# A change to a kernel

A Trainium2 kernel in Tile. Each change is traced through the code before it is run; then its result is given, and at the end why.

## The inputs

From the reference program:

~~~python
D_MODEL = 1024
BATCH = 1
SEQ = 512
DEPTH = 1
SG_WIDTH = 512
SG_GROUPS = 8
SG_GROUP_DIM = SG_WIDTH // SG_GROUPS
CHUNK = 128
CV_WIDTH = 512
CV_KERNEL = 31
SB_HEADS = 8
SB_HEAD_DIM = 64
SB_WIDTH = SB_HEADS * SB_HEAD_DIM
Q_BLOCK = 128
N_BRANCH = 3
D_FF = 2816
FFN_KERNEL = 3
IN_COLS = 2 * SG_WIDTH + 2 * CV_WIDTH + 3 * SB_WIDTH + N_BRANCH * D_MODEL
EPS = 1e-6
D_RNN = 1024
N_RNN_BLOCKS = 8
RNN_BLOCK = D_RNN // N_RNN_BLOCKS
CONV_WIDTH = 4
LRU_C = 8.0
HEAD_DIM = 64
N_Q_HEADS = 16
N_KV_HEADS = 4
Q_PER_KV = N_Q_HEADS // N_KV_HEADS
D_ATTN = N_Q_HEADS * HEAD_DIM
D_KV = N_KV_HEADS * HEAD_DIM
WINDOW = 128
BLOCK = 128
ROPE_DIM = HEAD_DIM // 4
ROPE_THETA = 500000.0
NORM_EPS = 1e-6
OFF_RNN_X = 0
OFF_RNN_G = OFF_RNN_X + D_RNN
OFF_Q = OFF_RNN_G + D_RNN
OFF_K = OFF_Q + D_ATTN
OFF_V = OFF_K + D_KV
OFF_ATTN_G = OFF_V + D_KV
OFF_MERGE_R = OFF_ATTN_G + D_ATTN
OFF_MERGE_A = OFF_MERGE_R + D_MODEL
D_IN = OFF_MERGE_A + D_MODEL
_drawn_inputs = setup_inputs
def setup_inputs(seed=0):
    out = dict(first_inputs(seed))
    for name, value in second_inputs(seed + 1).items():
        if name != "x":
            out[name + "_2"] = value
    return out
def setup_inputs(seed=0):
    import zlib
    import numpy as np
    out = dict(_drawn_inputs(seed))
    spreads = {}
    factors = {'sg_ln_g': 4.952,
     'sg_ln_b': 4.713,
     'cv_ln_g': 2.93,
     'cv_ln_b': 3.515,
     'q_norm_g': 7.554,
     'k_norm_g': 7.9,
     'norm_g_2': 8.0,
     'conv_b_2': 5.558,
     'lru_b_a_2': 42.343,
     'lru_b_x_2': 35.286,
     'attn_sinks_2': 38.72,
     'final_norm_g_2': 8.086}
    for name, (base, spread) in spreads.items():
        noise = np.random.default_rng([zlib.crc32(name.encode()), seed]).standard_normal(out[name].shape)
        drawn = base * np.exp(spread * noise) if base else spread * noise
        out[name] = __import__('jax').numpy.asarray(drawn.astype(out[name].dtype))
    for name, factor in factors.items():
        out[name] = (out[name] * factor).astype(out[name].dtype)
    return out
~~~

## The kernel

This version passes the check below.

~~~python
from contextlib import ExitStack
import concourse.bass as bass
import concourse.tile as tile
from concourse import mybir
from concourse._compat import with_exitstack
from concourse.masks import make_identity
F32 = mybir.dt.float32
F32R = mybir.dt.float32r
BF16 = mybir.dt.bfloat16
AF = mybir.ActivationFunctionType
ALU = mybir.AluOpType
P = 128
T = 512
D = 1024
KT = D // P
NT = T // P
NFF = 22
EPS = 1e-6
NEG = -1e30
CONV_LATE = 1200
URGENT = 300
CH = 8
C_U, C_V, C_P, C_G = 0, 512, 1024, 1536
C_Q, C_K, C_VV, C_GATE = 2048, 2560, 3072, 3584
B_U, B_GR, B_Q, B_K, B_V, B_GA, B_MR, B_MA = 0, 1024, 2048, 3072, 3328, 3584, 4608, 5632
def _tile_cols(base, m):
    return list(range(base + m * P, base + (m + 1) * P))
def _head_perm(base, m):
    kvp, j = divmod(m, 4)
    h0, h1 = (2 * kvp) * 4 + j, (2 * kvp + 1) * 4 + j
    return [base + h0 * 64 + e for e in range(64)] + [base + h1 * 64 + e for e in range(64)]
def weight_plan():
    plan = []
    def rows(k):
        return list(range(k * P, (k + 1) * P))
    def add(name, ks, cols):
        for k in ks:
            plan.append((name, rows(k), cols))
    K8, K4 = range(8), range(4)
    for base in (C_V, C_VV):
        for k in K8:
            for m in range(4):
                add("w_in", [k], _tile_cols(base, m))
    for m in range(4):
        add("w_in", K8, _tile_cols(C_G, m))
        add("w_in", K8, _tile_cols(C_P, m))
    for base in (C_U, C_Q, C_K):
        for m in range(4):
            add("w_in", K8, _tile_cols(base, m))
    for br, nm in enumerate(("w_a_out", "w_b_out")):
        for m in range(8):
            add("w_in", K8, _tile_cols(C_GATE + br * D, m))
            add(nm, K4, _tile_cols(0, m))
        for m in range(8 if br == 0 else 0):
            add("w_in", K8, _tile_cols(C_GATE + 2 * D, m))
    for m in range(8):
        add("w_c_out", K4, _tile_cols(0, m))
    for m in range(8):
        add("w_out", K8, _tile_cols(0, m))
    for m in range(NFF):
        add("w_up", K8, _tile_cols(0, m))
        add("w_up", K8, _tile_cols(0, m + NFF))
    for m in range(8):
        add("w_down", range(NFF), _tile_cols(0, m))
    for k in K8:
        for m in range(2):
            add("w_in_2", [k], _tile_cols(B_V, m))
    for m in range(2):
        add("w_in_2", K8, _tile_cols(B_K, m))
    for base in (B_Q, B_GA):
        for m in range(8):
            add("w_in_2", K8, _head_perm(base, m))
    for m in range(9):
        if m < 8:
            add("w_in_2", K8, _tile_cols(B_U, m))
            add("w_in_2", K8, _tile_cols(B_GR, m))
        if m > 0:
            plan.append(("lru_w_a_2", m - 1, None))
            plan.append(("lru_w_x_2", m - 1, None))
    for m in range(8):
        add("w_in_2", K8, _tile_cols(B_MR, m))
        add("w_rnn_out_2", K8, _tile_cols(0, m))
    for m in range(8):
        add("w_in_2", K8, _tile_cols(B_MA, m))
        for k in K8:
            plan.append(("w_attn_out_2", _head_perm(0, k), _tile_cols(0, m)))
    for m in range(8):
        add("w_o_2", K8, _tile_cols(0, m))
    return plan
N_CHUNK = len(weight_plan()) // CH
_PRM = [
    ("ln1_g", 8), ("b_gate", 24), ("cv_w", 124), ("cv_b", 4), ("cv_ln_g", 4), ("cv_ln_b", 4),
    ("q_norm_g", 1), ("k_norm_g", 1), ("ln2_g", 8), ("ffn_conv_w", 132), ("ffn_conv_b", 44),
    ("norm_g_2", 8), ("conv_w_2", 32), ("conv_b_2", 8), ("lru_b_a_2", 8), ("lru_b_x_2", 8),
    ("lru_lambda_2", 8), ("final_norm_g_2", 8),
]
PO, _n = {}, 0
for _k, _c in _PRM:
    PO[_k] = _n
    _n += _c
N_PRM = _n
@with_exitstack
def tile_hybrid_two_block(ctx, tc, xT, wts, prm_d, row_d, sgw_d, rope_d, sink_d, out):
    nc = tc.nc
    V, A, G, PE = nc.vector, nc.scalar, nc.gpsimd, nc.tensor
    const = ctx.enter_context(tc.tile_pool(name="const", bufs=1))
    wp = ctx.enter_context(tc.tile_pool(name="wp", bufs=3))
    pm = ctx.enter_context(tc.tile_pool(name="pm", bufs=4, space=bass.MemoryType.PSUM))
    cnt = [0]
    def nm(s):
        cnt[0] += 1
        return f"{s}{cnt[0]}"
    def bank(tag="mm"):
        return pm.tile([P, 512], F32, tag=tag, name=nm(tag))
    raw, conv = {}, {}
    def w_load(c):
        if c < N_CHUNK and c not in raw:
            raw[c] = wp.tile([P, CH * P], F32, tag="raw", bufs=2, name=f"raw{c}")
            if c == 0:
                for q in (slice(0, 512), slice(512, 1024)):
                    nc.sync.dma_start(out=raw[c][:, q], in_=wts[c][:, q])
            else:
                nc.sync.dma_start(out=raw[c], in_=wts[c])
    def w_split(c):
        if c < N_CHUNK and c not in conv:
            w_load(c)
            if c < N_CHUNK - 5:
                h = wp.tile([P, CH * P], F32R, tag="wh", name=f"wh{c}")
                l = wp.tile([P, CH * P], F32R, tag="wl", name=f"wl{c}")
            else:
                g = grp()
                h, l = (g[:, q : q + 2].rearrange("p a b -> p (a b)") for q in (0, 2))
            step = 512 if c == 0 else CH * P
            for o in range(0, CH * P, step):
                A.copy(out=h[:, o : o + step], in_=raw[c][:, o : o + step])
                V.tensor_tensor(
                    out=l[:, o : o + step], in0=raw[c][:, o : o + step],
                    in1=h[:, o : o + step].bitcast(F32), op=ALU.subtract,
                )
            conv[c] = (h, l)
    wpos = [0]
    def take(n, width=P):
        res = []
        for _ in range(n * P // width):
            c, o = divmod(wpos[0], CH)
            if o == 0 or not res:
                for cc in range(c, c + 3):
                    w_split(cc)
                for cc in range(c, c + 5):
                    w_load(cc)
            h, l = conv[c]
            res.append((h[:, o * P : o * P + width], l[:, o * P : o * P + width]))
            wpos[0] += width // P
        return res
    lanes, clk = {"a": [], "b": []}, {"t": 0, "credit": 0.0, "rate": 1.0, "a": 2, "b": 1}
    def add_bg(gen, lane="a"):
        task = [gen, 0, lane]
        lanes[lane].append(task)
        return task
    def step(task):
        cost, delay = next(task[0], (0, None))
        if delay is None:
            lanes[task[2]].remove(task)
        else:
            task[1] = clk["t"] + delay
        clk["credit"] -= cost
    def tick():
        clk["t"] += 1
        clk["credit"] = min(clk["credit"] + clk["rate"], 2 * clk["rate"] + 1)
        while clk["credit"] > 0:
            todo = [x for k in lanes for x in lanes[k][: clk[k]] if x[1] <= clk["t"]]
            if not todo:
                break
            step(todo[0])
    def finish(*tasks):
        for task in tasks:
            while task in lanes[task[2]]:
                step(task)
    spool = ctx.enter_context(tc.tile_pool(name="sums", bufs=1))
    dp = ctx.enter_context(tc.tile_pool(name="dram", bufs=1, space=bass.MemoryType.DRAM))
    spill = [dp.tile([P, T], F32, name=f"spill{m}") for m in range(KT)]
    prm = const.tile([P, N_PRM], F32, name="prm")
    n0 = PO["b_gate"]
    A.dma_start(out=prm[:, 0:n0], in_=prm_d[:, 0:n0])
    onesD = const.tile([P, P], F32, name="onesD")
    V.memset(onesD, 1.0 / D)
    onesDr = const.tile([P, P], F32R, name="onesDr")
    V.tensor_copy(out=onesDr, in_=onesD)
    ident = const.tile([P, P], F32, name="ident")
    make_identity(nc, ident)
    identB = const.tile([P, P], BF16, name="identB")
    V.tensor_copy(out=identB, in_=ident)
    zero = const.tile([P, 1], F32, name="zero")
    V.memset(zero, 0.0)
    eps = const.tile([P, 8], F32, name="eps")
    for i in range(8):
        V.memset(eps[:, i : i + 1], (i + 1) * EPS)
    gp = ctx.enter_context(tc.tile_pool(name="gp", bufs=14))
    def grp(dt=F32R):
        return gp.tile([P, 4, T], dt, tag="g", name=nm("g"))
    class Area:
        def __init__(self, name, **bufs):
            self.es = ExitStack()
            self.pool = self.es.enter_context(tc.tile_pool(name=name, bufs=1, reuse_waits="tile"))
            self.bufs = bufs
        def tile(self, shape, dt=F32, tag="t"):
            return self.pool.tile(shape, dt, tag=tag, bufs=self.bufs[tag], name=nm(tag))
        def tmp(self, dt=F32):
            return self.tile([P, T], dt)
        def close(self):
            self.es.close()
    area = [None]
    def tmp(dt=F32):
        return area[0].tmp(dt)
    def urgent():
        return tc.high_priority(offset=URGENT)
    def pr(name, i=0):
        return prm[:, PO[name] + i : PO[name] + i + 1]
    def split(src, h, l, eng="a"):
        if eng == "a":
            A.copy(out=h, in_=src)
        else:
            V.tensor_copy(out=h, in_=src)
        V.tensor_tensor(out=l, in0=src, in1=h.bitcast(F32), op=ALU.subtract)
    def mm3(ps, l, r, start, stop):
        (lh, ll), (rh, rl) = l, r
        PE.matmul(ps, lhsT=lh, rhs=rh, start=start, stop=False)
        PE.matmul(ps, lhsT=lh, rhs=rl, start=False, stop=False)
        PE.matmul(ps, lhsT=ll, rhs=rh, start=False, stop=stop)
    def project(acts, n=None, tag="mm"):
        n = n or len(acts)
        ps = bank(tag)
        w = take(n)
        for k in range(n):
            mm3(ps, w[k], acts[k], k == 0, k == n - 1)
            if k % 4 == 3:
                tick()
        return ps
    def split_eps(src, h, l, times=1):
        A.activation(h, src, AF.Identity, bias=eps[:, times - 1 : times])
        V.scalar_tensor_tensor(
            out=l, in0=src, scalar=times * EPS, in1=h.bitcast(F32), op0=ALU.add, op1=ALU.subtract
        )
    def rsqrt(y, v, scale=1.0, tag="t"):
        A.activation(y, v, AF.Abs_reciprocal_sqrt, scale=scale)
        t = area[0].tile([P, v.shape[-1]], F32, tag)[0 : v.shape[0]]
        V.scalar_tensor_tensor(out=t, in0=y, scalar=-0.5 * scale, in1=y, op0=ALU.mult, op1=ALU.mult)
        V.tensor_tensor(out=t, in0=t, in1=v, op=ALU.mult)
        V.scalar_tensor_tensor(out=y, in0=t, scalar=1.5, in1=y, op0=ALU.add, op1=ALU.mult)
    def mean_sq(S, tok=False, tag="aux", times=8):
        n = S.shape[-1]
        sh, sl = tmp(F32R)[:, 0:n], tmp(F32R)[:, 0:n]
        if times:
            split_eps(S, sh, sl, times)
        else:
            split(S, sh, sl)
        ps = bank(tag)[:, 0:n]
        PE.matmul(ps, lhsT=onesDr, rhs=sh, start=True, stop=False)
        PE.matmul(ps, lhsT=onesDr, rhs=sl, start=False, stop=True)
        if not tok:
            return ps, None
        pt = bank(tag)
        for i in range(NT):
            c = slice(i * P, (i + 1) * P)
            PE.matmul(pt[:, 2 * i : 2 * i + 2], lhsT=sh[:, c], rhs=onesDr[:, 0:2], start=True, stop=False)
            PE.matmul(pt[:, 2 * i : 2 * i + 2], lhsT=sl[:, c], rhs=onesDr[:, 0:2], start=False, stop=True)
        return ps, pt
    def rms_r(ps):
        y = tmp()[:, 0 : ps.shape[-1]]
        rsqrt(y, ps)
        return y
    def rms_tok(pt):
        y = area[0].tile([P, 2 * NT], F32, "s")
        rsqrt(y, pt[:, 0 : 2 * NT], tag="s")
        return y
    def scaled_parts(x, g, h, l):
        A.activation(h, x, AF.Identity, scale=g)
        V.scalar_tensor_tensor(
            out=l, in0=x, scalar=g, in1=h.bitcast(F32), op0=ALU.mult, op1=ALU.subtract
        )
    def pieces(hs, ls):
        return [(hs[k // 4][:, k % 4], ls[k // 4][:, k % 4]) for k in range(4 * len(hs))]
    def split_all(srcs):
        res = pieces([grp() for _ in srcs], [grp() for _ in srcs])
        for k, (h, l) in enumerate(res):
            split(srcs[k // 4][:, k % 4], h, l)
        return res
    def accumulate_sq(S, x, first):
        if first:
            A.activation(S, x, AF.Square)
        else:
            sq = tmp()[:, 0 : x.shape[-1]]
            A.activation(sq, x, AF.Square)
            V.tensor_tensor(out=S, in0=S, in1=sq, op=ALU.add)
    area[0] = Area("b1", t=12, s=6, qk=2, B=3, stat=1, sel=1, selb=1, mneg=1, zeros=1)
    warm = tmp(BF16)
    V.memset(warm, 0.0)
    ps = bank("aux")
    for _ in range(12):
        PE.matmul(ps, lhsT=warm[:, 0:P], rhs=warm, start=True, stop=True)
    xs = [grp(F32), grp(F32)]
    for k in range(KT):
        nc.sync.dma_start(out=xs[k // 4][:, k % 4], in_=xT[k])
        if k < 2:
            w_load(k)
    nc.sync.dma_start(out=prm[:, n0:], in_=prm_d[:, n0:])
    xs = [xs[k // 4][:, k % 4] for k in range(KT)]
    xgH, xgL = [grp(), grp()], [grp(), grp()]
    xg = pieces(xgH, xgL)
    S = tmp()
    hH, hL = [grp(), grp()], [grp(), grp()]
    hh = pieces(hH, hL)
    vv = grp(F32)
    rt = {}
    def normed():
        ps, pt = mean_sq(S, tok=True)
        rt["tok"] = rms_tok(pt)
        R0 = rms_r(ps)
        for j in range(KT):
            hf = tmp()
            V.scalar_tensor_tensor(
                out=hf, in0=xs[j], scalar=pr("ln1_g", j), in1=R0, op0=ALU.mult, op1=ALU.mult
            )
            split(hf, *hh[j])
    for k in range(2):
        scaled_parts(xs[k], pr("ln1_g", k), *xg[k])
        accumulate_sq(S, xs[k], k == 0)
    pvs = []
    for which in range(2):
        pv = [bank(("mm", "aux")[which]) for _ in range(NT)]
        pvs.append(pv)
        for k in range(KT):
            (w,) = take(4, 512)
            for t in range(NT):
                c = slice(t * P, (t + 1) * P)
                mm3(pv[t], (xg[k][0][:, c], xg[k][1][:, c]), w, k == 0, k == KT - 1)
            if which == 0 and k + 2 < KT:
                scaled_parts(xs[k + 2], pr("ln1_g", k + 2), *xg[k + 2])
                accumulate_sq(S, xs[k + 2], False)
            if which == 0 and k == KT - 1:
                normed()
    sgw = grp(F32)[:, 0:2].rearrange("p a b -> p (a b)")
    nc.sync.dma_start(out=sgw, in_=sgw_d)
    row = grp(F32)[:, 0:3].rearrange("p a b -> p (a b)")
    nc.sync.dma_start(out=row, in_=row_d)
    st = area[0].tile([P, 4 * NT], F32, "stat")
    vs = grp(F32)
    for t in range(NT):
        A.activation(
            vs[:, t], pvs[0][t], AF.Gelu_apprx_tanh, scale=rt["tok"][:, 2 * t : 2 * t + 1],
            accum_out=st[:, t : t + 1],
        )
    for t in range(NT):
        r = rt["tok"][:, 2 * t : 2 * t + 1]
        A.activation(vv[:, t], pvs[1][t], AF.Identity, scale=r)
    def sg_norm():
        for g in range(8):
            c = slice(g * P, (g + 1) * P)
            G.affine_select(
                out=sgw[:, c], in_=sgw[:, c], compare_op=ALU.is_ge, fill=0.0, base=0,
                pattern=[[1, P]], channel_multiplier=-1,
            )
        V.tensor_scalar(out=st[:, 0:NT], in0=st[:, 0:NT], scalar1=1.0 / 512, scalar2=None, op0=ALU.mult)
        for t in range(NT):
            v = vs[:, t]
            V.tensor_scalar(out=v, in0=v, scalar1=st[:, t : t + 1], scalar2=None, op0=ALU.subtract)
            sq = tmp()
            A.activation(sq, v, AF.Square, accum_out=st[:, NT + t : NT + t + 1])
            yield 0.4, 0
        rs = st[:, 2 * NT : 3 * NT]
        V.tensor_scalar(
            out=st[:, NT : 2 * NT], in0=st[:, NT : 2 * NT], scalar1=1.0 / 512, scalar2=EPS, op0=ALU.mult, op1=ALU.add
        )
        rsqrt(rs, st[:, NT : 2 * NT], tag="s")
        yield 0.5, 0
        for t in range(NT):
            v = vs[:, t]
            V.scalar_tensor_tensor(
                out=v, in0=v, scalar=rs[:, t : t + 1], in1=row[:, 0:T], op0=ALU.mult, op1=ALU.mult
            )
            V.tensor_tensor(out=v, in0=v, in1=row[:, T : 2 * T], op=ALU.add)
            yield 1.3, 0
    norm_task = add_bg(sg_norm())
    cin, acc = grp(F32), grp(F32)
    def conv31(i):
        c, a = cin[:, i], acc[:, i]
        A.activation(a, c, AF.Identity, scale=pr("cv_w", 30 * 4 + i), bias=pr("cv_b", i))
        with tc.high_priority(offset=-CONV_LATE):
            for d in range(1, 31):
                V.scalar_tensor_tensor(
                    out=a[:, d:T], in0=c[:, 0 : T - d], scalar=pr("cv_w", (30 - d) * 4 + i), in1=a[:, d:T],
                    op0=ALU.mult, op1=ALU.add,
                )
    clk.update(rate=1.6)
    for i in range(4):
        ps = project(hh)
        sg = tmp()
        A.activation(sg, ps, AF.Sigmoid)
        ps = project(hh)
        V.tensor_tensor(out=cin[:, i], in0=sg, in1=ps, op=ALU.mult)
        conv31(i)
    us = grp(F32)
    for m in range(4):
        ps = project(hh)
        A.activation(us[:, m], ps, AF.Gelu_apprx_tanh)
    finish(norm_task)
    ya4 = grp(F32)
    def sg_mix():
        for m in range(4):
            ps = bank("aux")
            for c in range(NT):
                for e in range(2):
                    g = 2 * m + e
                    PE.matmul(
                        ps[e * 64 : e * 64 + 64, c * P : (c + 1) * P], lhsT=vs[:, c, g * 64 : g * 64 + 64],
                        rhs=sgw[:, g * P : (g + 1) * P], start=True, stop=True,
                    )
            ya = ya4[:, m].rearrange("p (c t) -> p c t", c=NT)
            bs = row[:, 2 * T + m * P : 2 * T + (m + 1) * P].unsqueeze(1).to_broadcast([P, NT, P])
            V.tensor_tensor(out=ya, in0=ps.rearrange("p (c t) -> p c t", c=NT), in1=bs, op=ALU.add)
            V.tensor_tensor(out=ya4[:, m], in0=ya4[:, m], in1=us[:, m], op=ALU.mult)
            yield 1.3, 1
    mix_task = add_bg(sg_mix())
    selD = tmp()
    V.memset(selD, 0.0)
    for j in range(4):
        V.memset(selD[0:64, 10 * j : 10 * j + 1], 1.0 / 64)
        V.memset(selD[64:128, 10 * j + 1 : 10 * j + 2], 1.0 / 64)
    sel = area[0].tile([P, 32], F32R, "sel")
    V.tensor_copy(out=sel, in_=selD[:, 0:32])
    selB = area[0].tile([64, 4, P], F32R, "selb")
    zeros = area[0].tile([P, T], F32, "zeros")
    V.memset(zeros, 0.0)
    selBf = tmp()
    V.memset(selBf, 0.0)
    for base in (0, 32):
        blk = selBf[base : base + 8]
        V.memset(blk, 1.0)
        blk = blk.rearrange("p (a b) -> p a b", a=4)
        G.affine_select(
            out=blk, in_=blk, compare_op=ALU.is_ge, fill=0.0, base=0, pattern=[[P, 4], [1, P]],
            channel_multiplier=-64,
        )
        G.affine_select(
            out=blk, in_=blk, compare_op=ALU.is_ge, fill=0.0, base=63, pattern=[[-P, 4], [-1, P]],
            channel_multiplier=64,
        )
    V.tensor_copy(out=selB, in_=selBf[0:64].rearrange("p (a b) -> p a b", a=4))
    mneg = tmp()
    V.memset(mneg[:, 0:P], NEG)
    G.affine_select(
        out=mneg[:, 0:P], in_=mneg[:, 0:P], compare_op=ALU.is_ge, fill=0.0, base=0,
        pattern=[[1, P]], channel_multiplier=-1,
    )
    mnegB = area[0].tile([P, P], BF16, "mneg")
    V.tensor_copy(out=mnegB, in_=mneg[:, 0:P])
    def qk_norm(f, gname, scale):
        parts = []
        for j in range(4):
            sq = tmp()
            A.activation(sq, f[:, j], AF.Square)
            sh, sl = tmp(F32R), tmp(F32R)
            split_eps(sq, sh, sl)
            parts.append((sh, sl))
            yield 0.6, 0
            if j % 2 == 1:
                yield 0, 2
                if j == 1:
                    pss = bank("aux")
                for i in (j - 1, j):
                    s8 = sel[:, 8 * i : 8 * i + 8]
                    PE.matmul(pss[0:8], lhsT=s8, rhs=parts[i][0], start=i == 0, stop=False)
                    PE.matmul(pss[0:8], lhsT=s8, rhs=parts[i][1], start=False, stop=i == 3)
        r2 = tmp(F32R)
        A.copy(out=r2[0:64], in_=zeros[0:64])
        with urgent():
            y = tmp()
            rsqrt(y[0:8], pss[0:8])
            if scale != 1.0:
                V.tensor_scalar(out=y[0:8], in0=y[0:8], scalar1=scale, scalar2=None, op0=ALU.mult)
            A.copy(out=r2[0:8], in_=y[0:8])
            V.tensor_tensor(out=r2[32:40], in0=y[0:8], in1=r2[0:8].bitcast(F32), op=ALU.subtract)
        yield 3.5, 5
        for j in range(4):
            ps = bank("aux")
            PE.matmul(ps, lhsT=selB[:, j], rhs=r2[0:64], start=True, stop=True)
            V.scalar_tensor_tensor(
                out=f[:, j], in0=f[:, j], scalar=pr(gname), in1=ps, op0=ALU.mult, op1=ALU.mult
            )
            yield 0.66, 0
    fq, fk = grp(F32), grp(F32)
    heads, ready = [], []
    def queue_heads():
        yield from qk_norm(fq, "q_norm_g", 0.125)
        while len(ready) < 2:
            yield 0, 1
        yield from qk_norm(fk, "k_norm_g", 1.0)
        heads.extend(add_bg(attention(m)) for m in range(4))
    for f in (fq, fk):
        for m in range(4):
            A.copy(out=f[:, m], in_=project(hh))
        ready.append(f)
        if f is fq:
            qk_task = add_bg(queue_heads())
    def high_low(f, r, o, g):
        A.copy(out=g[r], in_=f[r])
        V.tensor_tensor(out=g[o], in0=f[r], in1=g[r].bitcast(F32), op=ALU.subtract)
    def low_high(g, r, o, g2):
        A.copy(out=g2[o], in_=g[r].bitcast(F32))
        A.copy(out=g2[r], in_=g[o].bitcast(F32))
    yc = []
    offs = [0, 128, 384, 768]
    def attention(m):
        Bs = []
        for hf in range(2):
            r, o = slice(hf * 64, hf * 64 + 64), slice(64 - hf * 64, 128 - hf * 64)
            g = area[0].tile([P, 3, T], F32R, "qk")
            high_low(fq[:, m], r, o, g[:, 0])
            high_low(fk[:, m], r, o, g[:, 1])
            low_high(g[:, 1], r, o, g[:, 2])
            yield 1.2, 2 if m == 0 else 1
            Bt = area[0].tile([P, 1280], F32, "B")
            Bs.append(Bt)
            for i in (3, 2, 1, 0):
                cx = (i + 1) * P
                qs = slice(i * P, cx)
                ps = bank("aux")
                PE.matmul(ps[:, 0:cx], lhsT=g[:, 0, qs], rhs=g[:, 1, 0:cx], start=True, stop=False)
                PE.matmul(ps[:, 0:cx], lhsT=g[:, 0, qs], rhs=g[:, 2, 0:cx], start=False, stop=False)
                PE.matmul(ps[:, qs], lhsT=identB, rhs=mnegB, start=False, stop=True)
                F, R = tmp(), tmp()
                Bi = Bt[:, offs[i] : offs[i] + cx]
                A.activation(F[:, 0:cx], ps[:, 0:cx], AF.Sigmoid, scale=-1.0)
                A.activation(Bi, ps[:, 0:cx], AF.Sigmoid)
                V.tensor_tensor_scan(
                    out=R[:, 0:cx][:, ::-1], data0=F[:, 0:cx][:, ::-1], data1=zero.to_broadcast([P, cx]),
                    initial=1.0, op0=ALU.mult, op1=ALU.add,
                )
                V.tensor_tensor(out=Bi[:, 0 : cx - 1], in0=Bi[:, 0 : cx - 1], in1=R[:, 1:cx], op=ALU.mult)
                yield 0.2 + 0.27 * (i + 1), 0 if i else 1
        po = bank("aux")
        parts = {}
        def transposed(j):
            n = (NT - j) * P
            for e in range(2):
                ps = bank("aux")
                for i in range(j, NT):
                    PE.transpose(
                        ps[:, (i - j) * P : (i - j + 1) * P],
                        Bs[e][:, offs[i] + j * P : offs[i] + (j + 1) * P], ident,
                    )
                parts[j, e] = tmp()[:, 0:n]
                if e == 0:
                    A.copy(out=parts[j, e], in_=ps[:, 0:n])
                else:
                    V.tensor_copy(out=parts[j, e], in_=ps[:, 0:n])
        def weighted(j):
            for e in range(2):
                PE.matmul(
                    po[e * 64 : e * 64 + 64, j * P : T], lhsT=vv[:, j, m * P + e * 64 : m * P + e * 64 + 64],
                    rhs=parts[j, e], start=j == 0, stop=j == NT - 1,
                )
        for j in range(NT):
            transposed(j)
            yield 0.1 + 0.13 * (NT - j), 1
            if j > 0:
                weighted(j - 1)
        weighted(NT - 1)
        if not yc:
            yc.append(grp(F32))
        A.copy(out=yc[0][:, m], in_=po)
        yield 0, 0
    def cv_norm():
        def mean2(tiles, times):
            s = tmp()
            V.tensor_tensor(out=s, in0=tiles[0], in1=tiles[1], op=ALU.add)
            V.tensor_tensor(out=s, in0=s, in1=tiles[2], op=ALU.add)
            V.tensor_tensor(out=s, in0=s, in1=tiles[3], op=ALU.add)
            return mean_sq(s, times=times)[0]
        ts = [acc[:, i] for i in range(4)]
        ps = mean2(ts, 0)
        yield 2.4, 0
        for i in range(4):
            V.scalar_tensor_tensor(out=ts[i], in0=ps, scalar=-2.0, in1=ts[i], op0=ALU.mult, op1=ALU.add)
        sqs = []
        for i in range(4):
            sqs.append(tmp())
            A.activation(sqs[i], ts[i], AF.Square)
        yield 2.4, 0
        ps = mean2(sqs, 4)
        r = tmp()
        rsqrt(r, ps, 2.0)
        yield 4.8, 0
        for i in range(4):
            V.tensor_tensor(out=ts[i], in0=ts[i], in1=r, op=ALU.mult)
            sg = tmp()
            A.activation(sg, ts[i], AF.Sigmoid, scale=pr("cv_ln_g", i), bias=pr("cv_ln_b", i))
            V.tensor_scalar(
                out=ts[i], in0=ts[i], scalar1=pr("cv_ln_g", i), scalar2=pr("cv_ln_b", i),
                op0=ALU.mult, op1=ALU.add,
            )
            V.tensor_tensor(out=ts[i], in0=ts[i], in1=sg, op=ALU.mult)
            yield 1.6, 0
    finish(mix_task)
    mg = [grp(F32), grp(F32)]
    mg = [mg[m // 4][:, m % 4] for m in range(KT)]
    clk.update(rate=1.7)
    def gate(m, br, sg):
        A.activation(sg, project(hh), AF.Sigmoid, bias=pr("b_gate", br * 8 + m))
        return sg
    for br, y in enumerate((ya4, acc)):
        if br == 1:
            finish(cv_task)
        ys = split_all([y])
        for m in range(KT):
            sg = gate(m, br, tmp())
            ps = project(ys)
            if br == 0:
                V.tensor_tensor(out=mg[m], in0=sg, in1=ps, op=ALU.mult)
            else:
                V.tensor_tensor(out=sg, in0=sg, in1=ps, op=ALU.mult)
                V.tensor_tensor(out=mg[m], in0=mg[m], in1=sg, op=ALU.add)
        if br == 0:
            cv_task = add_bg(cv_norm(), "b")
            sgs = [grp(F32), grp(F32)]
            sgs = [gate(m, 2, sgs[m // 4][:, m % 4]) for m in range(KT)]
    finish(qk_task)
    finish(*heads)
    ys = split_all(yc)
    mgs = pieces([grp(), grp()], [grp(), grp()])
    for m in range(KT):
        ps = project(ys)
        V.tensor_tensor(out=sgs[m], in0=sgs[m], in1=ps, op=ALU.mult)
        V.tensor_tensor(out=mg[m], in0=mg[m], in1=sgs[m], op=ALU.add)
        split(mg[m], *mgs[m])
    area[0].close()
    area[0] = Area("ffn", t=12, s=6, g=3)
    def residual(ps, res, x, g, parts, S, m, scale=None):
        V.tensor_tensor(out=x, in0=ps, in1=res, op=ALU.add)
        scaled_parts(x, g, *parts)
        accumulate_sq(S, x, m == 0)
    X = [grp(F32), grp(F32)]
    X = [X[m // 4][:, m % 4] for m in range(KT)]
    xg = pieces([grp(), grp()], [grp(), grp()])
    S = tmp()
    xres = []
    for m in range(KT):
        x = tmp()
        nc.sync.dma_start(out=x, in_=xT[m])
        ps = project(mgs)
        residual(ps, x, X[m], pr("ln2_g", m), xg[m], S, m)
    with urgent():
        R1 = rms_r(mean_sq(S)[0])
    h2 = pieces([grp(), grp()], [grp(), grp()])
    def norm2():
        for k in range(KT):
            hf = tmp()
            V.scalar_tensor_tensor(
                out=hf, in0=X[k], scalar=pr("ln2_g", k), in1=R1, op0=ALU.mult, op1=ALU.mult
            )
            split(hf, *h2[k])
            yield 1.3, 0
    norm_task = add_bg(norm2())
    clk.update(rate=0.7)
    EARLY = 3
    ffs = []
    def up_conv(m, early):
        y, a = project(xg if early else h2), tmp()
        if early:
            ps, y = y, tmp()
            V.tensor_tensor(out=y, in0=ps, in1=R1, op=ALU.mult)
        A.activation(a, y, AF.Identity, scale=pr("ffn_conv_w", 88 + m), bias=pr("ffn_conv_b", m))
        for d in (1, 2):
            V.scalar_tensor_tensor(
                out=a[:, d:T], in0=y[:, 0 : T - d], scalar=pr("ffn_conv_w", (2 - d) * 44 + m), in1=a[:, d:T],
                op0=ALU.mult, op1=ALU.add,
            )
        return a
    cur = []
    for m in range(NFF):
        if m == EARLY:
            finish(norm_task)
        a = up_conv(m, m < EARLY)
        A.activation(a, a, AF.Silu)
        b = up_conv(m + NFF, m < EARLY)
        V.tensor_tensor(out=a, in0=a, in1=b, op=ALU.mult)
        if not cur:
            ng = len(ffs) // 2
            cur = [area[0].tile([P, 4, T], F32R, "g") if ng < 3 else grp()]
            cur = [cur[0][:, q] for q in range(4)]
        h, l = cur.pop(0), cur.pop(0)
        split(a, h, l)
        ffs.append((h, l))
    xg3 = pieces([grp(), grp()], [grp(), grp()])
    S = spool.tile([P, T], F32, name="S2")
    for m in range(KT):
        ps = project(ffs)
        residual(ps, X[m], X[m], pr("norm_g_2", m), xg3[m], S, m)
        nc.sync.dma_start(out=spill[m], in_=X[m])
    area[0].close()
    area[0] = Area("b2", t=10, s=24, v=1, p=4, u=6, rope=2, mask=1, sink=1, s8=3)
    VV = area[0].tile([P, NT, 256], F32, "v")
    pv = [bank("aux") for _ in range(NT)]
    for k in range(KT):
        (w,) = take(2, 256)
        for t in range(NT):
            c = slice(t * P, (t + 1) * P)
            mm3(pv[t][:, 0:256], (xg3[k][0][:, c], xg3[k][1][:, c]), w, k == 0, k == KT - 1)
    cos, sin = area[0].tile([P, T], F32, "rope"), area[0].tile([P, T], F32, "rope")
    nc.sync.dma_start(out=cos, in_=rope_d[0])
    nc.sync.dma_start(out=sin, in_=rope_d[1])
    sink = area[0].tile([P, 16], F32, "sink")
    nc.sync.dma_start(out=sink, in_=sink_d)
    mask = area[0].tile([P, 2 * P], F32, "mask")
    V.memset(mask, 0.0)
    G.affine_select(
        out=mask[:, 0:P], in_=mask[:, 0:P], compare_op=ALU.is_gt, fill=8 * NEG, base=0,
        pattern=[[1, P]], channel_multiplier=-1,
    )
    G.affine_select(
        out=mask[:, P : 2 * P], in_=mask[:, P : 2 * P], compare_op=ALU.is_ge, fill=8 * NEG, base=0,
        pattern=[[-1, P]], channel_multiplier=1,
    )
    with urgent():
        ps, pt = mean_sq(S, tok=True, tag="mm")
        R2 = rms_r(ps)
        rtok = rms_tok(pt)
        V.tensor_tensor(out=cos, in0=cos, in1=R2, op=ALU.mult)
        V.tensor_tensor(out=sin, in0=sin, in1=R2, op=ALU.mult)
    lam = prm[:, PO["lru_lambda_2"] : PO["lru_lambda_2"] + 8]
    sp4, hb = area[0].tile([P, 8], F32, "s8"), area[0].tile([P, 16], F32, "s8")
    def softplus():
        def s8():
            return area[0].tile([P, 8], F32, "s")
        ab, e, z, w, q = s8(), s8(), s8(), s8(), s8()
        V.tensor_scalar(out=ab, in0=lam, scalar1=-1.0, scalar2=None, op0=ALU.mult)
        V.tensor_tensor(out=ab, in0=ab, in1=lam, op=ALU.min)
        A.activation(e, ab, AF.Exp)
        V.tensor_scalar(out=z, in0=e, scalar1=2.0, scalar2=None, op0=ALU.add)
        V.reciprocal(out=z, in_=z)
        V.tensor_tensor(out=z, in0=z, in1=e, op=ALU.mult)
        V.tensor_tensor(out=w, in0=z, in1=z, op=ALU.mult)
        V.tensor_scalar(out=q, in0=w, scalar1=1.0 / 19, scalar2=1.0 / 17, op0=ALU.mult, op1=ALU.add)
        for d in (15, 13, 11, 9, 7, 5, 3, 1):
            V.tensor_tensor(out=q, in0=q, in1=w, op=ALU.mult)
            V.tensor_scalar(out=q, in0=q, scalar1=1.0 / d, scalar2=None, op0=ALU.add)
        V.tensor_tensor(out=q, in0=q, in1=z, op=ALU.mult)
        V.tensor_scalar(out=q, in0=q, scalar1=8.0, scalar2=None, op0=ALU.mult)
        V.tensor_scalar(out=sp4, in0=lam, scalar1=-4.0, scalar2=0.0, op0=ALU.mult, op1=ALU.max)
        V.tensor_tensor(out=sp4, in0=sp4, in1=q, op=ALU.add)
        V.tensor_scalar(
            out=hb, in0=prm[:, PO["lru_b_a_2"] : PO["lru_b_a_2"] + 16], scalar1=0.5, scalar2=None, op0=ALU.mult
        )
    softplus()
    h3 = pieces([grp(), grp()], [grp(), grp()])
    def norm3():
        for k in range(KT):
            hf = tmp()
            V.scalar_tensor_tensor(
                out=hf, in0=X[k], scalar=pr("norm_g_2", k), in1=R2, op0=ALU.mult, op1=ALU.mult
            )
            split(hf, *h3[k])
            yield 1.3, 0
    norm_task = add_bg(norm3())
    clk.update(rate=0.5)
    def rope(ps):
        f, sh = tmp(), tmp()
        V.stream_shuffle(sh, ps, [i + 8 if i < 8 else i - 8 if i < 16 else i for i in range(32)])
        V.tensor_tensor(out=f, in0=ps, in1=cos, op=ALU.mult)
        V.tensor_tensor(out=sh, in0=sh, in1=sin, op=ALU.mult)
        V.tensor_tensor(out=f, in0=f, in1=sh, op=ALU.add)
        return f
    for t in range(NT):
        A.activation(VV[:, t], pv[t][:, 0:256], AF.Identity, scale=rtok[:, 2 * t : 2 * t + 1])
    lo, hi = slice(0, 64), slice(64, 128)
    KS = [grp(), grp()]
    for kvp in range(2):
        f = rope(project(xg3))
        for e, (r, o) in enumerate(((lo, hi), (hi, lo))):
            high_low(f, r, o, KS[kvp][:, 2 * e])
            low_high(KS[kvp][:, 2 * e], r, o, KS[kvp][:, 2 * e + 1])
    ya = []
    def window_attention(kvp, n):
        nk = P if n == 0 else 2 * P
        qs = slice(n * P, (n + 1) * P)
        ks = slice((n + 1) * P - nk, (n + 1) * P)
        prs = []
        for e in range(2):
            kv = 2 * kvp + e
            pr4 = area[0].tile([P, 4, 256], F32, "p")
            prs.append(pr4)
            m4, nm4, es, sm = (area[0].tile([P, 4], F32, "s") for _ in range(4))
            for jp in range(2):
                ps = bank("aux")
                for d in range(2):
                    j = 2 * jp + d
                    z = ps[:, d * 256 : d * 256 + nk]
                    q = QS[kv][:, j, qs]
                    PE.matmul(z, lhsT=q, rhs=KS[kvp][:, 2 * e, ks], start=True, stop=False)
                    PE.matmul(z, lhsT=q, rhs=KS[kvp][:, 2 * e + 1, ks], start=False, stop=True)
                    V.tensor_tensor_reduce(
                        out=pr4[:, j, 0:nk], in0=z, in1=mask[:, 2 * P - nk : 2 * P], op0=ALU.add, op1=ALU.max,
                        scale=0.125, scalar=sink[:, kv * 4 + j : kv * 4 + j + 1], accum_out=m4[:, j : j + 1],
                    )
                yield 0.85, 0
            V.tensor_scalar(out=nm4, in0=m4, scalar1=-1.0, scalar2=None, op0=ALU.mult)
            V.tensor_tensor(out=es, in0=sink[:, kv * 4 : kv * 4 + 4], in1=m4, op=ALU.subtract)
            A.activation(es, es, AF.Exp)
            for j in range(4):
                A.activation(
                    pr4[:, j, 0:nk], pr4[:, j, 0:nk], AF.Exp, bias=nm4[:, j : j + 1], accum_out=sm[:, j : j + 1]
                )
            yield 0.2, 1
            V.tensor_tensor(out=sm, in0=sm, in1=es, op=ALU.add)
            V.reciprocal(out=sm, in_=sm)
            for j in range(4):
                V.tensor_scalar(
                    out=pr4[:, j, 0:nk], in0=pr4[:, j, 0:nk], scalar1=sm[:, j : j + 1], scalar2=None, op0=ALU.mult
                )
            yield 1.2, e
        po = bank("aux")
        parts = {}
        def transposed(kb):
            for e in range(2):
                ps = bank("aux")
                for j in range(4):
                    PE.transpose(ps[:, j * P : (j + 1) * P], prs[e][:, j, kb * P : (kb + 1) * P], ident)
                parts[kb, e] = tmp()
                if e == 0:
                    A.copy(out=parts[kb, e], in_=ps)
                else:
                    V.tensor_copy(out=parts[kb, e], in_=ps)
        def weighted(kb):
            blk = n - nk // P + 1 + kb
            for e in range(2):
                f = kvp * P + e * 64
                PE.matmul(
                    po[e * 64 : e * 64 + 64], lhsT=VV[:, blk, f : f + 64], rhs=parts[kb, e], start=kb == 0,
                    stop=kb == nk // P - 1,
                )
        for kb in range(nk // P):
            transposed(kb)
            yield 0.6, 1
            if kb > 0:
                weighted(kb - 1)
        weighted(nk // P - 1)
        y = ya[kvp][:, :, qs]
        V.scalar_tensor_tensor(
            out=y, in0=po.rearrange("p (a b) -> p a b", a=4), scalar=0.5, in1=y, op0=ALU.mult, op1=ALU.mult
        )
        yield 0.66, 0
    def silu2(ps, out):
        t = tmp()
        A.activation(t, ps, AF.Tanh, scale=0.5)
        V.scalar_tensor_tensor(out=out, in0=t, scalar=1.0, in1=ps, op0=ALU.add, op1=ALU.mult)
    QS = [grp() for _ in range(4)]
    for kvp in range(2):
        for j in range(4):
            f = rope(project(xg3))
            high_low(f, lo, hi, QS[2 * kvp][:, j])
            high_low(f, hi, lo, QS[2 * kvp + 1][:, j])
    finish(norm_task)
    clk.update(rate=1.5)
    units = []
    for kvp in range(2):
        ya.append(grp(F32))
        for j in range(4):
            silu2(project(h3), ya[kvp][:, j])
        units += [add_bg(window_attention(kvp, n)) for n in range(NT)]
    yr = [grp(F32), grp(F32)]
    def lru(m, u, uh, ul):
        ps, pi = project([(uh, ul)]), project([(uh, ul)])
        t, i, v = tmp(), tmp(), tmp()
        A.activation(t, ps, AF.Tanh, scale=0.5, bias=hb[:, m : m + 1])
        A.activation(i, pi, AF.Tanh, scale=0.5, bias=hb[:, 8 + m : 9 + m])
        V.tensor_scalar(out=t, in0=t, scalar1=1.0, scalar2=sp4[:, m : m + 1], op0=ALU.add, op1=ALU.mult)
        a = tmp()
        A.activation(a, t, AF.Exp, scale=-1.0)
        A.activation(t, t, AF.Tanh)
        V.tensor_tensor(out=v, in0=a, in1=a, op=ALU.mult)
        V.scalar_tensor_tensor(out=v, in0=v, scalar=1.0, in1=t, op0=ALU.add, op1=ALU.mult)
        A.activation(v, v, AF.Sqrt, scale=1.0 / 16)
        V.scalar_tensor_tensor(out=i, in0=i, scalar=1.0, in1=u, op0=ALU.add, op1=ALU.mult)
        V.tensor_tensor(out=v, in0=v, in1=i, op=ALU.mult)
        V.tensor_tensor_scan(out=a, data0=a, data1=v, initial=0.0, op0=ALU.mult, op1=ALU.add)
        y = yr[m // 4][:, m % 4]
        V.tensor_tensor(out=y, in0=y, in1=a, op=ALU.mult)
    late = None
    clk.update(rate=0.5)
    for m in range(9):
        if m < 8:
            ps = project(h3)
            u = area[0].tile([P, T], F32, "u")
            A.activation(u, ps, AF.Identity, scale=pr("conv_w_2", 24 + m), bias=pr("conv_b_2", m))
            for d in (1, 2, 3):
                V.scalar_tensor_tensor(
                    out=u[:, d:T], in0=ps[:, 0 : T - d], scalar=pr("conv_w_2", (3 - d) * 8 + m), in1=u[:, d:T],
                    op0=ALU.mult, op1=ALU.add,
                )
            uh, ul = area[0].tile([P, T], F32R, "u"), area[0].tile([P, T], F32R, "u")
            split(u, uh, ul)
            silu2(project(h3), yr[m // 4][:, m % 4])
        if late:
            lru(*late)
        late = (m, u, uh, ul)
    clk.update(rate=1.5)
    mg = [grp(F32), grp(F32)]
    mg = [mg[m // 4][:, m % 4] for m in range(KT)]
    for br in range(2):
        if br == 1:
            finish(*units)
        ys = split_all(yr if br == 0 else ya)
        if br == 1:
            mgs = pieces([grp(), grp()], [grp(), grp()])
        for m in range(KT):
            t = tmp()
            A.activation(t, project(h3), AF.Tanh, scale=0.5)
            ps = project(ys)
            if br == 0:
                V.scalar_tensor_tensor(out=mg[m], in0=t, scalar=1.0, in1=ps, op0=ALU.add, op1=ALU.mult)
            else:
                V.scalar_tensor_tensor(out=t, in0=t, scalar=1.0, in1=ps, op0=ALU.add, op1=ALU.mult)
                V.tensor_tensor(out=mg[m], in0=mg[m], in1=t, op=ALU.add)
                split(mg[m], *mgs[m])
    X = [grp(F32), grp(F32)]
    for m in range(KT):
        nc.sync.dma_start(out=X[m // 4][:, m % 4], in_=spill[m])
    ws = [take(KT) for _ in range(KT)]
    for c in (slice(0, T // 2), slice(T // 2, T)):
        S = tmp()[:, c]
        for m in range(KT):
            ps = bank()[:, c]
            for k in range(KT):
                mm3(ps, ws[m][k], (mgs[k][0][:, c], mgs[k][1][:, c]), k == 0, k == KT - 1)
            x = X[m // 4][:, m % 4, c]
            V.scalar_tensor_tensor(out=x, in0=ps, scalar=0.5, in1=x, op0=ALU.mult, op1=ALU.add)
            if m < KT - 1:
                accumulate_sq(S, x, m == 0)
            else:
                sq = tmp()[:, c]
                A.activation(sq, x, AF.Square)
            V.tensor_scalar(out=x, in0=x, scalar1=pr("final_norm_g_2", m), scalar2=None, op0=ALU.mult)
            if m == KT - 2:
                sh, sl = tmp(F32R)[:, c], tmp(F32R)[:, c]
                split_eps(S, sh, sl, 8)
        ps = bank("aux")[:, c]
        PE.matmul(ps, lhsT=onesDr, rhs=sh, start=True, stop=False)
        PE.matmul(ps, lhsT=onesDr, rhs=sl, start=False, stop=False)
        PE.matmul(ps, lhsT=onesD, rhs=sq, start=False, stop=True)
        with urgent():
            R3 = rms_r(ps)
        for m in range(0, KT, 2):
            y = area[0].tile([P, 2, T // 2], F32)
            x = X[m // 4][:, m % 4 : m % 4 + 2, c]
            V.tensor_tensor(out=y, in0=x, in1=R3.unsqueeze(1).to_broadcast([P, 2, T // 2]), op=ALU.mult)
            (nc.sync if m % 4 else A).dma_start(out=out[m : m + 2, :, c].rearrange("a p t -> p a t"), in_=y)
    area[0].close()
    assert wpos[0] == CH * N_CHUNK
def _pack(inp):
    import numpy as np
    f32 = np.float32
    a = {k: np.asarray(v) for k, v in inp.items()}
    w = np.empty((N_CHUNK, P, CH, P), f32)
    for i, (name, r, c) in enumerate(weight_plan()):
        src = a[name][0]
        w[i // CH, :, i % CH] = src[r] if c is None else src[r[0] : r[-1] + 1, c[0] : c[-1] + 1] if (
            r[-1] - r[0] == P - 1 and c[-1] - c[0] == P - 1
        ) else src[np.ix_(r, c)]
    cols = []
    for name, n in _PRM:
        v = a[name].reshape(-1)
        v = np.concatenate([v, v]) if v.size == 64 else v
        cols.append(v.reshape(n, P).T)
    def wide(v):
        return np.broadcast_to(v.reshape(1, -1), (P, v.size))
    sgb = np.repeat(a["sg_b"][0].reshape(4, 2, P), 64, axis=1).transpose(1, 0, 2).reshape(P, 4 * P)
    row = np.concatenate([wide(a["sg_ln_g"]), wide(a["sg_ln_b"]), sgb], axis=1)
    pos = np.arange(T, dtype=f32)
    inv = f32(500000.0) ** (-np.arange(0, 16, 2, dtype=f32) / f32(16))
    ang = (pos[:, None] * inv[None, :]).astype(f32)
    co, si = np.cos(ang).T.astype(f32), np.sin(ang).T.astype(f32)
    cos, sin = np.ones((P, T), f32), np.zeros((P, T), f32)
    for b in (0, 64):
        cos[b : b + 8] = cos[b + 8 : b + 16] = co
        sin[b : b + 8] = -si
        sin[b + 8 : b + 16] = si
    arrays = dict(
        xT=a["x"][0].T.reshape(KT, P, T), wts=w.reshape(N_CHUNK, P, CH * P), prm=np.concatenate(cols, axis=1),
        row=row, sgw=a["sg_w"][0].transpose(2, 0, 1).reshape(P, 8 * P), rope=np.stack([cos, sin]),
        sink=wide(a["attn_sinks_2"]),
    )
    return {k: np.ascontiguousarray(v, dtype=f32) for k, v in arrays.items()}
def kernel(**inputs):
    import concourse.bacc as bacc
    import numpy as np
    from concourse.bass_utils import run_bass_kernel_spmd
    arrays = {f"in_{k}": v for k, v in _pack(inputs).items()}
    nc = bacc.Bacc("TRN2", target_bir_lowering=False, num_devices=1)
    args = {
        k[3:]: nc.dram_tensor(k, v.shape, mybir.dt.from_np(v.dtype), kind="ExternalInput").ap()
        for k, v in arrays.items()
    }
    out = nc.dram_tensor("out", (KT, P, T), F32, kind="ExternalOutput").ap()
    with tile.TileContext(nc) as tc:
        tile_hybrid_two_block(
            tc, args["xT"], args["wts"], args["prm"], args["row"], args["sgw"], args["rope"], args["sink"], out
        )
    r = run_bass_kernel_spmd(nc, [arrays], core_ids=[0])
    got = r.results[0]["out"]
    return np.ascontiguousarray(got.reshape(D, T).T).reshape(1, T, D)
~~~

## The check

Each version is built for the chip and then run in the instruction-level simulator with its race detector on. The run must end, and the outputs must be finite and agree with the reference within bounds. A version can fail by a data race, a semaphore race, a deadlock, NaN or inf, wrong values, a read of memory that it has not written, or a refusal by the build. The simulator fills memory that was never written with NaN and refuses most reads of bytes that still belong to an earlier tile. Tile gives a tile its slot at its first write; tiles of one tag take their slots in the order in which the code first writes them, while other ready work may be reordered; a deadlock over slots is found when the kernel is built. The race detector takes semaphore waits and drains, with what follows from them, as order. Queue order serves between TensorE's matmuls and transposes, except in the row-tile case below; on another engine it does not order a compute instruction's write after an earlier compute instruction's read, whatever the distance. It also counts as data races, when nothing orders them, two engines on one PSUM bank and 32-partition quadrant, reads included; two matmuls from different row tiles of one tiling mode into one bank and quadrant; and two Pool instructions in which different Q7 cores both read or both write the same 16 partitions, the cores being counted from each operand's start partition. A wait on an engine's compute instruction covers its earlier compute instructions. Most reads of SBUF or PSUM bytes last written under another tensor's name are refused, padding included.

## Change 1, to the kernel above

~~~diff
--- before.py
+++ after.py
@@ -518,7 +518,7 @@
             high_low(fq[:, m], r, o, g[:, 0])
             high_low(fk[:, m], r, o, g[:, 1])
             low_high(g[:, 1], r, o, g[:, 2])
-            yield 1.2, 2 if m == 0 else 1
+            yield 1.2, 3 if m == 0 else 1
             Bt = area[0].tile([P, 1280], F32, "B")
             Bs.append(Bt)
             for i in (3, 2, 1, 0):
~~~

### Trace

1. One hunk, in `attention(m)`: `yield 1.2, 2 if m == 0 else 1` becomes `yield 1.2, 3 if m == 0 else 1`. No operand changes. The delay alters when head 0 resumes relative to head 1, hence the code order of first writes in tags `qk` (2), `B` (3), `t` (12) and the four `aux` banks.

2. Mechanism. `step` sets `task[1] = clk["t"] + delay`; `tick` adds the rate, caps credit at `2 * rate + 1`, and steps the first ready task among two of lane a while credit is positive. With rate 1.7 the cap is 4.4. Number a head's steps: s1 prep; s2..s5 are i=3,2,1,0 (costs 1.28, 1.01, 0.74, 0.47, with delay 1 after the last); s6 prep for the other half; s7..s10 the same i; s11..s14 the transposes. The first `B` tile is written in s2, the second in s7, and the last reads of both are in s14.

3. Start of the heads. Count ticks from the first fk projection. The fq norm's 3.5-cost step falls at tick 5 and is ready at 10. Tick 10 (cap 4.4 reached) pays four 0.66 steps, then starts fk's norm. Its 3.5-cost step falls at tick 14 and is ready at 19. Five idle-delay ticks refill credit to 4.4, so tick 19 is insensitive to earlier rounding: 4.4 - 2.64 = 1.76, the heads are added, head 0 s1 leaves 0.56, head 1 s1 leaves -0.64. Head 1 is ready at 20; head 0 at 22 now, formerly 21.

4. The old order, as a check of the model. Tick 20: h1 s2. 21: h0 s2, s3. 22: h0 s4, s5. 23: h0 s6, h1 s3. 24: h1 s4, s5. 25: h0 s7, s8. 26: h0 s9, s10. 27: h0 s11, h1 s6. 28: h0 s12, h1 s7. The fourth `B` tile is head 1's second; until h0 s14 at tick 30, only h1 s7 and s8 hold banks, beside `po` and one transpose bank. Four banks suffice, which agrees with the pass.

5. The new order. Tick 20: 1.06, h1 s2, -0.22. 21: 1.48, h1 s3 and s4, -0.27. 22: 1.43, h0 s2 and s3, -0.86. 23: 0.84, h0 s4 and s5, -0.37. 24: 1.33, h0 s6 (ready 27), h1 s5, -0.34. 25: 1.36, h1 s6, 0.16. 26: 1.86, h1 s7 and s8, -0.43. 27: 1.27, h0 s7, -0.01. 28: 1.69, h0 s8 and s9, -0.06. 29: 1.64, h0 s10, then h1 s9 and s10. 30: h0 s11.

6. Tag `B`: first writes are now h1 first, h0 first, h1 second, h0 second. Bufs is 3, so head 0's second tile is the fourth and waits. Does one of the three free itself? Head 0's first is read in `transposed`, whose last reads are in h0 s14. Head 1's two are read until h1 s14. So a slot frees only through one of these.

7. Could head 1 run ahead of the stalled write? It still needs s9 and s10, each with `ps = bank("aux")`, and these are coded after h0 s7..s10. Each of those four writes its own `ps`, and `A.activation(Bi, ps[:, 0:cx], AF.Sigmoid)` reads it while writing the slotless `Bt`. Therefore all four `ps` stay live. Four `aux` banks, four held: h1 s9's `ps` gets none. The projections use tag `mm` and cannot free them.

8. Could head 0 advance instead? `po` and the transpose banks of h0 s11 come later in the `aux` order still, so they wait behind the same banks. And `transposed` with e=1 reads the unwritten tile. The circle is closed: h0's second `B` waits for a transposing head, head 1 waits for an `aux` bank, the banks wait for h0's second `B`.

9. Remaining tags. `qk`: one live `g` per head, each head's old one last read in its s5 before s6, so two slots serve. In `t`, `F` and `R` pairs die within their step except while stalled. Neither tag gives back an `aux` bank.

10. No dependency is removed, and Tile still draws all waits, so races and stale reads have no opening here. The slot cycle follows from the code order rather than timing on the chip. The forecast is a deadlock over slots, found at build.

Verdict before the run: it deadlocks (chance of passing: 5 in 100).

### Result

The version deadlocked.

~~~text
DeadlockException: Deadlock detected!
Tile B197_1978 (needed by I-1986, InstActivation from kernel.py::534) is waiting for a slot of tag 'B' of pool 'b1' (bufs=3); all of that tag's slots are held by B154_1740, B166_1804, B188_1936.
Tile aux211_2051 (needed by I-2052, InstMatmult from kernel.py::528) is waiting for a slot of tag 'aux' of pool 'pm' (bufs=4); all of that tag's slots are held by aux198_1979, aux201_2001, aux204_2011, aux208_2041.
Tile qk282_2384 (needed by I-2385, InstTensorCopy from kernel.py::506) is waiting for a slot of tag 'qk' of pool 'b1' (bufs=2); all of that tag's slots are held by qk186_1915, qk266_2284.
Tile mm278_2355 (needed by I-2362, InstMatmult from kernel.py::227) is waiting for a slot of tag 'mm' of pool 'pm' (bufs=4); all of that tag's slots are held by mm218_2073, mm237_2159, mm248_2199, mm267_2292.
Tile wh45_2412 (needed by I-2414, InstTensorCopy from kernel.py::135) is waiting for a slot of tag 'wh' of pool 'wp' (bufs=3); all of that tag's slots are held by wh42_2200, wh43_2293, wh44_2356.
Tile raw47_2416 (needed by I-2417, InstDMACopy from kernel.py::123) is waiting for a slot of tag 'raw' of pool 'wp' (bufs=2); all of that tag's slots are held by raw45_2297, raw46_2360.
If the tiles on a line above must be live at the same time, raise bufs= for their tag or give some of them another tag.
  line 1004, in kernel: with tile.TileContext(nc) as tc:
~~~

## Trying a fix

Steps 6 to 8 found it: B197 is head 0's second tile, B154, B166 and B188 hold the three slots, and aux211 is head 1's s9 bank behind four stalled ones. The repair must let the older head finish first; a fourth B slot costs 5120 bytes per partition.

~~~diff
--- before.py
+++ after.py
@@ -520,4 +520,6 @@
             low_high(g[:, 1], r, o, g[:, 2])
             yield 1.2, 3 if m == 0 else 1
+            while hf == 1 and m > 0 and heads[m - 1] in lanes["a"]:
+                yield 0, 1
             Bt = area[0].tile([P, 1280], F32, "B")
             Bs.append(Bt)
~~~

Each head's second B is now coded after the previous head has ended, so at most three B tiles, one po and two qk tiles stay live. Finishing heads in order cannot spin. The risk is later code: heads run more serially. By the model, head 0 ends at tick 32, before sgs, and head 3's second prep falls at tick 44, before branch 1's split needs two groups at about 48. That should fit 14 slots. Chance of passing: 88 in 100.

The patched version passed the check.

The pass confirms that the guard removes the slot cycle with the delay of 3 kept; the patched version was not run on a chip. It does not confirm the forecast's ticks 32, 44 and 48. "The repair must let the older head finish first" is too strong: before the change, by step 4, head 1's `s7` and `s8` were coded before head 0 ended, and that version passed. The guard therefore orders more than needed. Writing the older head's second `B` before the younger one's is not enough by itself, however. Were the guard to wait only for that write, the tick count would put head 1's `s7`, `s8` and `s9` before head 0's `s13`. Their three stalled banks and head 0's `po` would hold all four `aux` slots, and head 0's next transpose would find none. A narrower guard must also leave the older head a bank for its transposes; none was run.

## Why change 1 failed

Within a tag, Tile gives slots at the first write, in the order in which the code writes the tiles; the check states this. A tile that finds all slots held needs a holder that can finish without the banks kept by the stalled instructions. Before the change, by the tick count, head 0's second `B` was third and head 1's second was fourth. That fourth tile waited on head 0, which the four `aux` banks let finish.

On a chip. The build stops while the instructions are being ordered, so no program exists and nothing reaches a chip.

The trace in hindsight. Steps 5 to 8 decided it: the tick count put head 0's second `B` tile fourth, and step 7 found the four banks that keep head 1 from its next score. The message's holders and waiters agree with that order. Recounting steps 3 and 5 gives the credits they print, including -0.64 at tick 19, and recounting step 4 gives its order. The `qk` wait listed is likely no separate cause: by step 9 two slots suffice until the stall, and the patched version passed with `qk` still at two. No step rested on left-out lines.

To carry over. When a change alters the delay between interleaved generators that share slot tags, recount the order of first writes per tag, and check that the tile left without a slot waits on a holder that can finish without the banks its own stalled instructions keep.
